# A change to a kernel

A Trainium2 kernel in raw Bass. Each change is traced through the code before it is run; then its result is given, and at the end why.

## The inputs

From the reference program:

~~~python
D_MODEL = 1024
BATCH = 1
SEQ = 512
DEPTH = 1
MIX_WIDTH = D_MODEL
ATT_WIDTH = MIX_WIDTH // 2
ATT_HEAD_DIM = 64
ATT_HEADS = ATT_WIDTH // ATT_HEAD_DIM
ROT_DIM = ATT_HEAD_DIM // 4
ROPE_THETA = 500000.0
MOBA_BLOCK = 256
MOBA_TOPK = 3
Q_CHUNK = 128
MLSTM_WIDTH = MIX_WIDTH - ATT_WIDTH
MLSTM_HEADS = 4
MLSTM_HEAD_DIM = MLSTM_WIDTH // MLSTM_HEADS
MLSTM_CHUNK = 64
CONV_WIDTH = 4
NORM_EPS = 1e-6
IN_SPLITS = (ATT_WIDTH,) * 4 + (MLSTM_WIDTH,) * 5 + (MLSTM_HEADS,) * 2
kernel_name = 'hybrid_moba_mlstm_block'
_drawn_inputs = setup_inputs
def setup_inputs(seed: int = 0) -> dict:
    key = jax.random.key(seed)
    ks = jax.random.split(key, 12)
    f32 = jnp.float32
    nrm = lambda k, shape: jax.random.normal(k, shape, f32)
    in_cols = sum(IN_SPLITS)
    return {
        'x': nrm(ks[0], (BATCH, SEQ, D_MODEL)),
        'pre_norm_g': 1.0 + 0.05 * nrm(ks[1], (DEPTH, D_MODEL)),
        'w_in': nrm(ks[2], (DEPTH, D_MODEL, in_cols)) * D_MODEL ** -0.5,
        'mlstm_i_bias': 0.1 * nrm(ks[3], (DEPTH, MLSTM_HEADS)),
        'mlstm_f_bias': jnp.linspace(3.0, 6.0, MLSTM_HEADS, dtype=f32)[None, :] + 0.01 * nrm(ks[4], (DEPTH, MLSTM_HEADS)),
        'conv_w': nrm(ks[5], (DEPTH, CONV_WIDTH, 2 * MLSTM_WIDTH)) * CONV_WIDTH ** -0.5,
        'conv_b': 0.01 * nrm(ks[6], (DEPTH, 2 * MLSTM_WIDTH)),
        'attn_out_g': 1.0 + 0.05 * nrm(ks[7], (DEPTH, ATT_WIDTH)),
        'mlstm_out_g': 1.0 + 0.05 * nrm(ks[8], (DEPTH, MLSTM_WIDTH)),
        'w_out': nrm(ks[9], (DEPTH, MIX_WIDTH, D_MODEL)) * MIX_WIDTH ** -0.5,
        'post_norm_g': 1.0 + 0.05 * nrm(ks[10], (DEPTH, D_MODEL)),
    }
def setup_inputs(seed=0):
    import zlib
    import numpy as np
    out = dict(_drawn_inputs(seed))
    spreads = {}
    factors = {'mlstm_i_bias': 200.0, 'conv_b': 8.0, 'mlstm_out_g': 12.237, 'attn_out_g': 3.435}
    for name, (base, spread) in spreads.items():
        noise = np.random.default_rng([zlib.crc32(name.encode()), seed]).standard_normal(out[name].shape)
        drawn = base * np.exp(spread * noise) if base else spread * noise
        out[name] = jnp.asarray(drawn.astype(out[name].dtype))
    for name, factor in factors.items():
        out[name] = (out[name] * factor).astype(out[name].dtype)
    return out
~~~

## The kernel

This version passes the check below. Parts that the changes do not touch are left out, as marked.

~~~python
from contextlib import ExitStack
import numpy as np
import concourse.bass as bass
from concourse import mybir
F32 = mybir.dt.float32
F32R = mybir.dt.float32r
ALU = mybir.AluOpType
ACT = mybir.ActivationFunctionType
P = 128
SEQ = 512
D = 1024
NT = SEQ // P
NK = D // P
AW = 512
AH, DH = 8, 64
MH, MD = 4, 128
MV = MD + 2
ROT = DH // 4
HALF = ROT // 2
KCONV = 4
EPS = 1e-6
FAR = -1e30
BIG = 3e38
Q_SCALE = DH ** -0.5
K_SCALE = MD ** -0.5
AQ, AK, AV, AZ, MQ, MK, MVC, MO, MZ, MG = (AW * i for i in range(10))
SLOTS = [("in", "cols", k, MVC) for k in range(NK)]
for _h in range(MH):
    for _c in (MQ, MK):
        SLOTS += [("in", "heads", k, _c + _h * MD) for k in (0, 4)]
for _c in (AZ, AK, AV, AQ, MZ, MO):
    SLOTS += [("in", "cols", k, _c) for k in range(NK)]
for _r in (4, 0):
    SLOTS += [("out", "cols", _r + k, c * AW) for c in range(2) for k in range(4)]
S_MV, S_QK, S_AZ, S_AK, S_AV, S_AQ, S_MZ, S_MO, S_OM, S_OA = 0, 8, 24, 32, 40, 48, 56, 64, 72, 80
NSLOT = len(SLOTS)
RAW = 4
RING = 8
AHEAD = 6
X_AFTER = {3: 1, 5: 2, 7: 3}
R_PRE, R_AG, R_MG, R_CB, R_CW, R_END = 0, 8, 12, 16, 24, 56
F_E, F_U, F_ACC, F_PM, F_END = 0, 5120, 6152, 7176, 8200
F_X = 0
F_SC, F_SM, F_P, F_YA, F_XR, F_Y = 0, 1024, 2048, 3072, 4096, 6144
R_QK, R_MV, R_P = 0, 4096, 8256
R_KT, R_V, R_QT, R_PT, R_SIZE = 0, 4096, 8192, 12288, 14336
E_AT = [0, 2048, 3584, 4608]
P_AT = [0, 512, 896, 1152]
NU = NT * AH
U_AZ, U_AK, U_AV, U_AQ, U_MZ, U_MO, U_OM = 12, 16, 20, 24, 28, 32, 36
UNIT_SLOT = {3: S_QK, 15: S_AK, 19: S_AV, 23: S_AQ, 27: S_MZ, 31: S_MO, 35: S_OM, 42: S_OM + 4, 43: S_OA}
UNIT_SLOT.update({4 + n: S_QK + 2 * n + 2 for n in range(2 * MH)})
HEAD_AT = (S_QK + 8, S_QK + 12, S_QK + 17, S_QK + 22)
PE_ST = {HEAD_AT[h] + j: (h, j) for h in range(MH) for j in range(NT)}
PE_PV = {HEAD_AT[h] + NT + q: (h, q) for h in range(MH) for q in range(2)}
LAG_T, LAG_PV = 2, 3
EVENTS = {}
PRIORITY = ("q_T", "z_part", "om", "oa", "cut", "ya", "ya_sq", "ya_ms", "ya_gate", "z", "om_out", "y", "y_ms", "y_fin", "turn")
def _event(step, kind, *what):
    EVENTS.setdefault(step, []).append((kind, what))
_event(0, "q_T", 2)
_event(1, "q_T", 3)
Z_END = [0] + [3 * n - 1 for n in range(1, 2 * NT)]
for _n in range(1, 2 * NT):
    for _k in range(NK):
        _event(Z_END[_n] - 2 + _k // 3, "z_part", _n, _k)
        if _n in (NT - 1, 2 * NT - 1):
            _event(Z_END[_n] - 2 + _k // 3, "cut", (S_MO if _n == NT - 1 else S_OM) + _k)
    _event(Z_END[_n], "z", _n)
OM_START = Z_END[-1] + 1
for _n in range(2 * NT):
    for _k in range(4):
        _event(OM_START + _n, "om", _n, _k)
        if _n // 2 == NT - 1:
            _event(OM_START + _n, "cut", S_OA + 4 * (_n % 2) + _k)
    _event(OM_START + _n, "om_out", _n)
TURNS = [(Z_END[NT + _t] + 1, "ym", _t) for _t in range(NT)]
TURNS += [(OM_START + 1, "ya", 0), (OM_START + 2, "ya", 1), (AH * 3 + LAG_PV + 4, "ya", 2), (AH * 4 + LAG_PV + 2, "ya", 3)]
for _n, _turn in enumerate(TURNS):
    _event(_turn[0], "turn", _n)
OA_STEPS = ((30,) * 4 + (32,) * 4, (35,) * 4 + (36,) * 4, (37,) * 4 + (38,) * 4, (39,) * 8)
for _i, _steps in enumerate(OA_STEPS):
    _s = AH * _i + AH - 1 + LAG_PV
    _late = int(_i < NT - 1)
    _event(_s, "ya", _i)
    _event(_s + _late, "ya_sq", _i)
    _event(_s + 1 + _late, "ya_ms", _i)
    _event(_s + 2 + _late, "ya_gate", _i)
    for _k in range(8):
        _event(_steps[_k], "oa", _i, _k)
        if _k % 4 == 3:
            _event(_steps[_k], "y", _i, _k // 4)
    _event(_steps[-1] + 1, "y_ms", _i)
    _event(_steps[-1] + 2, "y_fin", _i)
STEPS = max(EVENTS) + 1
for _s in EVENTS:
    EVENTS[_s].sort(key=lambda e: PRIORITY.index(e[0]))
def _sharers():
    users, where, last, now = [("z", 0)], {}, {0: ("q", 0), 1: ("q", 1)}, 1
    for s in range(STEPS):
        starts = {"z_part": "z", "om": "om", "oa": "oa"}
        for kind, what in EVENTS.get(s, ()):
            if kind in starts and what[-1] % (NK if kind == "z_part" else 4) == 0:
                users.append((starts[kind], 2 * what[0] + what[1] // 4 if kind == "oa" else what[0]))
        users += [(kind, what[0]) for kind, what in EVENTS.get(s, ()) if kind == "turn"]
    for user in users:
        at = 1 - now
        if user[0] != "turn":
            now = at
        where[user] = (at, last[at])
        last[at] = user
    return where
SHARED = _sharers()
def unit(u):
    return NT - 1 - u // AH, u % AH
def build(nc, x, pre_g, w_in, i_bias, f_bias, conv_w, conv_b, attn_g, mlstm_g, w_out, post_g, rope, out):
    with ExitStack() as ctx:
        def sb(name, shape, dt=F32):
            return ctx.enter_context(nc.sbuf_tensor(name, shape, dt))
        def sem(name):
            return ctx.enter_context(nc.semaphore(name))
        xT_hi = sb("xT_hi", [P, NK, SEQ], F32R)
        xT_lo = sb("xT_lo", [P, NK, SEQ], F32R)
        w_raw = sb("w_raw", [P, RAW, AW])
        w_hi = sb("w_hi", [P, RING, AW], F32R)
        w_lo = sb("w_lo", [P, RING, AW], F32R)
        farena = sb("farena", [P, F_END])
        rarena = sb("rarena", [P, R_SIZE], F32R)
        silu_az = sb("silu_az", [P, NT, AW])
        gy = sb("gy", [P, 2, NT, AW])
        post = sb("post", [P, D])
        tmp = sb("tmp", [P, 2, AW])
        rbc = sb("rbc", [P, SEQ])
        junk = sb("junk", [P, D], mybir.dt.bfloat16)
        ident = sb("ident", [P, P])
        ones = sb("ones", [P, P])
        causal = sb("causal", [P, SEQ])
        causalT = sb("causalT", [P, P])
        rope_sb = sb("rope_sb", [P, NT, 2 * ROT])
        rtmp = sb("rtmp", [P, 2, AH * ROT])
        prow = sb("prow", [R_AG, P])
        prow2 = sb("prow2", [R_END - R_AG, P])
        pcol = sb("pcol", [P, R_END])
        wg_raw = sb("wg_raw", [P, NK, 8])
        wg_hi = sb("wg_hi", [P, NK, 32], F32R)
        wg_lo = sb("wg_lo", [P, NK, 32], F32R)
        bias8 = sb("bias8", [P, 8])
        bias32 = sb("bias32", [P, 32])
        bcol = sb("bcol", [16, 2])
        aT = sb("aT", [P, NT, 16])
        emt = sb("emt", [P, NT, MH])
        ssx = sb("ssx", [P, NT])
        msx = sb("msx", [P, NT])
        rx = sb("rx", [P, NT])
        mhalf = sb("mhalf", [P, NT])
        bns = sb("bns", [P, 2, 6])
        mva = sb("mva", [P, 2, 2])
        den = sb("den", [P, 2])
        iden = sb("iden", [P, 2])
        vs1 = sb("vs1", [P, 2])
        vs2 = sb("vs2", [P, 2])
        vr = sb("vr", [P, 2])
        hsc = sb("hsc", [P, 2])
        mx = sb("mx", [P, NU])
        rsum = sb("rsum", [P, NU])
        rrec = sb("rrec", [P, NU])
# ... lines 167 to 172 left out
        bank = [ctx.enter_context(nc.psum_tensor(f"bank{i}", [P, 512], F32)) for i in range(8)]
        def f_part(at, *shape):
            n = int(np.prod(shape))
            v = farena[:, at:at + n]
            return v if len(shape) == 1 else v.rearrange("p (a b) -> p a b", a=shape[0]) if len(shape) == 2 \
                else v.rearrange("p (a b c) -> p a b c", a=shape[0], b=shape[1])
        def r_part(at, *shape):
            n = int(np.prod(shape))
            v = rarena[:, at:at + n]
            return v if len(shape) == 1 else v.rearrange("p (a b) -> p a b", a=shape[0]) if len(shape) == 2 \
                else v.rearrange("p (a b c) -> p a b c", a=shape[0], b=shape[1])
        x_sb = f_part(F_X, NT, D)
# ... lines 185 to 193 left out
        pm_lo = r_part(R_P + 2560, 2, 1280)
        gate, ym = gy[:, 0], gy[:, 1]
        rows = [gy[0:16, i // 4, i % 4, :] for i in range(8)]
        gate_rows = gy[0:32, 1, 2, :]
# ... lines 198 to 202 left out
        prob = f_part(F_P, 2, SEQ)
        ya = f_part(F_YA, 2, AW)
        xr = f_part(F_XR, 2, D)
        yb = f_part(F_Y, 2, D)
        yg = (tmp[:].rearrange("p a c -> p (a c)"), f_part(F_SM, D))
        kT_hi = r_part(R_KT, 4, SEQ)
        kT_lo = r_part(R_KT + 4 * SEQ, 4, SEQ)
        v_hl = r_part(R_V, NT * AH, 2 * DH)
        qT = r_part(R_QT, 2 * NT, AW)
        pT = r_part(R_PT, 4, SEQ)
        g_dram = nc.dram_tensor("g_rows", (16, SEQ), F32, kind="Internal").ap()
# ... lines 214 to 322 left out
        def projected(eng, p):
            if p in UNIT_SLOT:
                eng.wait_ge(w_used, UNIT_SLOT[p])
            else:
                eng.wait_ge(proj_ps, sum(1 for q in range(p + 1) if q not in UNIT_SLOT))
        def shared(kind, n):
            return bank[SHARED[kind, n][0]]
        def turn_tile(n):
            step, kind, i = TURNS[n]
            return (0, i) if kind == "ym" else (4, NT - 1 - i)
        def store(sp, i):
            t = NT - 1 - i
            for c in range(2):
                cols = slice(c * AW, (c + 1) * AW)
                sp.wait_ge(out_ready, 2 * i + c + 1)
                sp.dma_start(out[0, t * P:(t + 1) * P, cols], xr[:, i % 2, cols]).then_inc(out_done[i], 16)
# ... lines 339 to 341 left out
            def load_x(t):
                sp.dma_start(x_sb[:, t, :], x2[t * P:(t + 1) * P, :]).then_inc(x_in[t], 16)
# ... lines 344 to 380 left out
        def _(g):
            def rows_of(p):
                return p.rearrange("o (c p) -> (o c) p", p=P)
# ... lines 384 to 409 left out
            def rsqrt(dst, src):
                return g.tensor_tensor(dst, src, mhalf[:, 0:src.shape[1]], ALU.pow)
# ... lines 412 to 424 left out
            def pm_low(n):
                h, j = n // NT, n % NT
                w = SEQ - P * j
                g.wait_ge(pm_hi_done, n + 1)
                part = (slice(None), h % 2, slice(P_AT[j], P_AT[j] + w))
                g.tensor_tensor(pm_lo[part], pm[:, n % 2, 0:w], pm_hi[part].bitcast(F32), ALU.subtract)\
                    .then_inc(pm_lo_done, 1)
# ... lines 432 to 437 left out
            def z_gate(n):
                t = n - NT
                g.wait_ge(z_done, n + 1)
                g.tensor_tensor(gate[:, t, :], gate[:, t, :], tmp[:, t % 2, :], ALU.mult).then_inc(gate_mul, 1)
                g.wait_ge(gate_mul, t + 1)
                if t == 0:
                    g.wait_ge(ym_done, 2 * MH)
                g.tensor_tensor(ym[:, t, :], ym[:, t, :], gate[:, t, :], ALU.mult).then_inc(ym_gated, 1)
            for s in range(STEPS):
                for kind, what in EVENTS.get(s, ()):
                    i = what[0]
                    if kind == "z" and i >= NT:
                        z_gate(i)
                    elif kind == "ya_ms":
                        g.wait_ge(msa_done, i + 1)
                        rsqrt(ra[:, i:i + 1], msa[:, i:i + 1]).then_inc(ra_done, 1)
                    elif kind == "y_ms":
                        g.wait_ge(msy_done, i + 1)
                        rsqrt(ry[:, i:i + 1], msy[:, i:i + 1]).then_inc(ry_done, 1)
        def az_evac(a, t):
            projected(a, U_AZ + t)
            a.activation(silu_az[:, t, :], bank[t][:], ACT.Silu, scale=rx[:, t:t + 1]).then_inc(az_done, 1)
        def z_evac(a, n):
            t = n % NT
            projected(a, U_MZ + n)
            if n >= NT + 2:
                a.wait_ge(gate_mul, t - 1)
            a.activation(gate[:, t, :] if n < NT else tmp[:, t % 2, :], shared("z", n)[:],
                         ACT.Silu if n < NT else ACT.Sigmoid, scale=rx[:, t:t + 1]).then_inc(z_done, 1)
        def om_evac(a, n):
            t, c = n // 2, n % 2
            projected(a, U_OM + n)
            a.wait_ge(turn_ps, t + 1)
            a.wait_ge(ym_gated, t + 1)
            a.activation(y_mlstm[:, c, t, :], shared("om", n)[:], ACT.Copy).then_inc(om_done, 1)
        def kt_high(a, t):
            a.wait_ge(kt_ps, t + 1)
            a.activation(kT_hi[:, :, t * P:(t + 1) * P], bank[6 + t % 2][:].rearrange("p (k c) -> p k c", k=4),
                         ACT.Copy).then_inc(kt_hi, 1)
        @block.scalar
        def _(a):
            links = [0]
            def link(ins):
                links[0] += 1
                ins.then_inc(achain, 1)
                a.wait_ge(achain, links[0])
            def cut(n):
                if n >= NSLOT:
                    return
                a.wait_ge(raw_in[n % RAW], 16 * (n // RAW + 1))
                if n >= RING:
                    a.wait_ge(w_used, n - RING + 1)
                a.activation(w_hi[:, n % RING, :], w_raw[:, n % RAW, :], ACT.Copy).then_inc(w_hi_done, 1)
            def x_hi(n):
                t, j = n // 2, n % 2
                a.wait_ge(xt_scaled, n + 1)
                a.activation(xT_hi[:, 4 * j:4 * j + 4, t * P:(t + 1) * P],
                             tmp[:, n % 2, :].rearrange("p (k c) -> p k c", k=4), ACT.Copy).then_inc(xt_hi, 1)
            def x_squares(t):
                if t:
                    a.wait_ge(ssx_done, t)
                a.wait_ge(x_in[t], 16 if t else 32)
                a.activation(junk[:], x_sb[:, t, :], ACT.Square, accum_out=ssx[:, t:t + 1]).then_inc(ssx_done, 1)
            def mv_high(t):
                projected(a, t)
                a.wait_ge(rx_done, 1)
                a.activation(mv_hi[:, t, :, 0:MD], bank[t][:].rearrange("p (h d) -> p h d", h=MH), ACT.Copy,
                             scale=rx[:, t:t + 1]).then_inc(mv_hi_done, 1)
            x_hi(0)
            cut(0)
            x_hi(1)
            for n in range(1, NK):
                cut(n)
            x_hi(2)
            x_hi(3)
# ... lines 513 to 522 left out
            for n in range(RING, RING + 4):
                cut(n)
            a.wait_ge(fgate_ps, 1)
            a.wait_ge(bcol_done, 1)
# ... lines 527 to 532 left out
            def decays(j):
                a.wait_ge(g_masked, j + 1)
                for h in range(MH):
                    a.activation(decay[j][:, h, :], decay[j][:, h, :], ACT.Exp,
                                 bias=aT[:, j, 4 * j + h:4 * j + h + 1]).then_inc(decay_done, 1)
            def conv_silu(n):
                a.wait_ge(conv_done, n + 1)
                a.activation(cacc[:, n % 2, :], cacc[:, n % 2, :], ACT.Silu).then_inc(silu_done, 1)
                a.wait_ge(silu_done, n + 1)
                if n >= 4:
                    a.wait_ge(st_ps, 4 * (n // 2 - 1))
                a.activation(qk_hi[:, n % 4, :], cacc[:, n % 2, :], ACT.Copy).then_inc(qk_hi_done, 1)
            def pm_high(n):
                h, j = n // NT, n % NT
                w = SEQ - P * j
                a.wait_ge(pm_done, n + 1)
                if h >= 2:
                    a.wait_ge(mpv_ps, 2 * (h - 1))
                a.activation(pm_hi[:, h % 2, P_AT[j]:P_AT[j] + w], pm[:, n % 2, 0:w], ACT.Copy).then_inc(pm_hi_done, 1)
            for b in range(S_QK, S_AV):
                if b == S_AK:
                    for t in range(NT):
                        az_evac(a, t)
                if b == S_QK:
                    cut(b + AHEAD - 2)
                    cut(b + AHEAD - 1)
                cut(b + AHEAD)
                if b == S_QK + 6:
                    a.wait_ge(aT_done, 1)
                    a.activation(emt[:], bank[6][:, 0:NT * 32].rearrange("p (t c) -> p t c", t=NT)[:, :, 16:16 + MH],
                                 ACT.Exp).then_inc(emt_done, 1)
                if b in (S_QK + 6, S_QK + 7):
                    for j in range(2):
                        decays(2 * (b - S_QK - 6) + j)
                if b % 2 == 1 and S_QK + 3 <= b < S_QK + 3 + 4 * MH:
                    conv_silu((b - S_QK - 3) // 2)
                if b in PE_ST:
                    h, j = PE_ST[b]
                    pm_high(h * NT + j)
            for b in range(S_AV, S_MZ):
                if b == S_AV:
                    for t in range(NT):
                        projected(a, U_AK + t)
                        a.activation(keys[:, t, :], bank[t][:], ACT.Copy, scale=rx[:, t:t + 1]).then_inc(k_raw, 1)
                if b == S_AQ:
                    for t in range(NT):
                        projected(a, U_AV + t)
                        a.activation(v_hl[:, t * AH:(t + 1) * AH, 0:DH], bank[t][:].rearrange("p (h d) -> p h d", h=AH),
                                     ACT.Copy, scale=rx[:, t:t + 1]).then_inc(v_hi_done, 1)
                cut(b + AHEAD)
                if S_AV + 2 <= b < S_AV + 6:
                    kt_high(a, b - S_AV - 2)
            def q_copy(i):
                t = NT - 1 - i
                projected(a, U_AQ + i)
                a.activation(queries[:, i, :], bank[i][:], ACT.Copy, scale=rx[:, t:t + 1]).then_inc(q_raw, 1)
            def q_high(i):
                a.wait_ge(qt_ps, i + 1)
                a.activation(qT[:, 2 * i, :], bank[4 + i][:], ACT.Copy).then_inc(qt_hi, 1)
            def turn_high(n):
                k, t = turn_tile(n)
                a.wait_ge(turn_scaled, n + 1)
                projected(a, U_MO + t)
                a.activation(xT_hi[:, k:k + 4, t * P:(t + 1) * P], turned[:, n % 2, :].rearrange("p (k c) -> p k c", k=4),
                             ACT.Copy).then_inc(turn_hi, 1)
            squares = {"ya": 0, "y": 0}
            def junk_free():
                a.wait_ge(ssx_done, NT)
                for kind, done in (("ya", ssa_done), ("y", ssy_done)):
                    if squares[kind]:
                        a.wait_ge(done, squares[kind])
            q_copy(0)
            q_copy(1)
            cut(S_MZ + AHEAD)
            q_copy(2)
            cut(S_MZ + AHEAD + 1)
            q_copy(3)
            q_high(0)
            q_high(1)
            z_evac(a, 0)
            for s in range(STEPS):
                if s < NU:
                    n = (unit(s)[0] + 1) * P
                    a.wait_ge(masked, s + 1)
                    if s >= 2:
                        a.wait_ge(pt_ps, s - 1)
                    a.activation(prob[:, s % 2, 0:n], sm[:, s % 2, 0:n], ACT.Exp, scale=-1.0, bias=mx[:, s:s + 1],
                                 accum_out=rsum[:, s:s + 1]).then_inc(prob_done, 1)
                for kind, what in EVENTS.get(s, ()):
                    if kind == "z":
                        z_evac(a, *what)
                    elif kind == "om_out":
                        om_evac(a, *what)
                u = s - LAG_T
                if 0 <= u < NU:
                    n = (unit(u)[0] + 1) * P
                    a.wait_ge(pt_ps, u + 1)
                    if u >= 2:
                        a.wait_ge(pv_ps, u - 1)
                    a.activation(pT[:, 2 * (u % 2), 0:n], bank[4 + u % 2][:, 0:n], ACT.Copy).then_inc(pt_hi, 1)
                for kind, what in EVENTS.get(s, ()):
                    i = what[0]
                    if kind == "q_T":
                        q_high(i)
                    elif kind == "cut":
                        cut(i)
                    elif kind == "turn":
                        turn_high(i)
                    elif kind == "ya_sq":
                        a.wait_ge(ya_done, i + 1)
                        junk_free()
                        squares["ya"] += 1
                        a.activation(junk[:, 0:AW], ya[:, i % 2, :], ACT.Square,
                                     accum_out=ssa[:, i:i + 1]).then_inc(ssa_done, 1)
                    elif kind == "y":
                        i, c = what
                        a.wait_ge(y_done, 2 * i + c + 1)
                        junk_free()
                        squares["y"] += 1
                        a.activation(junk[:, 0:AW], yb[:, i % 2, c * AW:(c + 1) * AW], ACT.Square,
                                     accum_out=ssy[:, 2 * i + c:2 * i + c + 1]).then_inc(ssy_done, 1)
        @block.vector
        def _(v):
            links = [0]
            def link(ins):
                links[0] += 1
                ins.then_inc(vchain, 1)
                v.wait_ge(vchain, links[0])
            def f32(ap):
                return ap.bitcast(F32)
            def cut(n):
                if n >= NSLOT:
                    return
                v.wait_ge(w_hi_done, n + 1)
                v.tensor_tensor(w_lo[:, n % RING, :], w_raw[:, n % RAW, :], f32(w_hi[:, n % RING, :]),
                                ALU.subtract).then_inc(w_lo_done, 1)
            def scaled(dst, src, row):
                return v.tensor_tensor(dst.rearrange("p (k c) -> p k c", k=4), src.rearrange("p (k c) -> p k c", k=4),
                                       pcol[:, row:row + 4].unsqueeze(2).to_broadcast([P, 4, P]), ALU.mult)
            def mv_low(t):
                v.wait_ge(mv_hi_done, t + 1)
                v.wait_ge(mv_ones, 2)
                v.scalar_tensor_tensor(out=mv_lo[:, t, :, 0:MD], in0=bank[t][:].rearrange("p (h d) -> p h d", h=MH),
                                       scalar=rx[:, t:t + 1], in1=f32(mv_hi[:, t, :, 0:MD]), op0=ALU.mult,
                                       op1=ALU.subtract).then_inc(mv_lo_done, 1)
            v.wait_ge(par_ps, 1)
            v.tensor_copy(pcol[:, 0:R_AG], bank[3][:, 0:R_AG]).then_inc(par_done, 1)
            v.wait_ge(par_done, 1)
            def x_scale(n):
                v.wait_ge(xt_ps, n + 1)
                if n >= 2:
                    v.wait_ge(xt_lo, n - 1)
                scaled(tmp[:, n % 2, :], bank[4 + n % 4][:], R_PRE + 4 * (n % 2)).then_inc(xt_scaled, 1)
            def x_low(n):
                t, j = n // 2, n % 2
                part = (slice(None), slice(4 * j, 4 * j + 4), slice(t * P, (t + 1) * P))
                v.wait_ge(xt_hi, n + 1)
                v.tensor_tensor(xT_lo[part], tmp[:, n % 2, :].rearrange("p (k c) -> p k c", k=4), f32(xT_hi[part]),
                                ALU.subtract).then_inc(xt_lo, 1)
            def x_cut(t):
                for n in (2 * t, 2 * t + 1):
                    x_scale(n)
                for n in (2 * t, 2 * t + 1):
                    x_low(n)
            x_scale(0)
            x_scale(1)
            x_low(0)
            for n in range(4):
                cut(n)
            x_low(1)
            for n in range(4, NK):
                cut(n)
            x_cut(1)
            x_cut(2)
            v.wait_ge(wg_in, 16)
            v.wait_ge(bias_in, 32)
            for q in range(2):
                raw = wg_raw[:, :, 4 * q:4 * q + 4].unsqueeze(2).to_broadcast([P, NK, NT, MH])
                hi = wg_hi[:, :, 16 * q:16 * q + 16].rearrange("p k (j h) -> p k j h", j=NT)
                lo = wg_lo[:, :, 16 * q:16 * q + 16].rearrange("p k (j h) -> p k j h", j=NT)
                link(v.tensor_copy(hi, raw))
                v.tensor_tensor(lo, raw, f32(hi), ALU.subtract).then_inc(wg_done, 1)
                v.tensor_copy(bias32[:, 16 * q:16 * q + 16].rearrange("p (j h) -> p j h", j=NT),
                              bias8[:, 4 * q:4 * q + 4].unsqueeze(1).to_broadcast([P, NT, MH])).then_inc(bias32_done, 1)
            x_cut(3)
            v.wait_ge(par2_ps, 1)
            v.tensor_copy(pcol[:, R_AG:], bank[3][:, 0:R_END - R_AG]).then_inc(par_done, 1)
            v.wait_ge(ssx_done, NT)
            v.tensor_scalar(msx[:], ssx[:], 1.0 / D, EPS, ALU.mult, ALU.add).then_inc(msx_done, 1)
            v.wait_ge(rx_done, 1)
            for t in range(NT):
                v.tensor_scalar(rbc[:, t * P:(t + 1) * P], ident[:], rx[:, t:t + 1], None,
                                ALU.mult).then_inc(diag_done, 1)
            for t in range(NT - 1):
                mv_low(t)
            cut(RING)
            cut(RING + 1)
            v.wait_ge(rbc_ps, 1)
            v.tensor_copy(rbc[:], bank[7][:]).then_inc(rbc_done, 1)
# ... lines 732 to 739 left out
            v.wait_ge(bcol_done, 1)
            cut(RING + 2)
            cut(RING + 3)
            v.wait_ge(fgate_ps, 1)
            v.tensor_scalar(rows[6], rows[6], bcol[:, 0:1], None, ALU.add).then_inc(igate_done, 1)
# ... lines 745 to 762 left out
            def conv_in(n):
                u = upad[:, n % 2, :]
                projected(v, 4 + n)
                v.wait_ge(rbc_done, 1)
                if n >= 2:
                    v.wait_ge(conv_done, n - 1)
                v.tensor_tensor(u[:, KCONV - 1:KCONV - 1 + SEQ], bank[n % 4][:], rbc[:], ALU.mult).then_inc(u_done, 1)
# ... lines 770 to 785 left out
            def qk_low(n):
                v.wait_ge(qk_hi_done, n + 1)
                v.tensor_tensor(qk_lo[:, n % 4, :], cacc[:, n % 2, :], f32(qk_hi[:, n % 4, :]),
                                ALU.subtract).then_inc(qk_lo_done, 1)
            def weighted(h, j):
                n = h * NT + j
                w = SEQ - P * j
                v.wait_ge(st_ps, n + 1)
                v.wait_ge(decay_done, MH * NT)
                if n >= 2:
                    v.wait_ge(pm_lo_done, n - 1)
                v.scalar_tensor_tensor(out=pm[:, n % 2, 0:w], in0=bank[4 + n % 2][:, 0:w], scalar=K_SCALE,
                                       in1=decay[j][:, h, :], op0=ALU.mult, op1=ALU.mult).then_inc(pm_done, 1)
# ... lines 799 to 816 left out
            def head_norm(n):
                h, t0 = n // 2, 2 * (n % 2)
                pv = bank[6 + n % 2][:, 0:2 * MV].rearrange("p (t c) -> p t c", t=2)
                v.wait_ge(vr_done, n + 1)
                link(v.tensor_tensor(hsc[:], vr[:], iden[:], ALU.mult))
                for q in range(2):
                    ins = v.tensor_scalar(ym[:, t0 + q, h * MD:(h + 1) * MD], pv[:, q, 0:MD], mva[:, q, 0:1],
                                          hsc[:, q:q + 1], ALU.subtract, ALU.mult)
                ins.then_inc(ym_done, 1)
            for b in range(S_QK, S_AV):
                if b == S_QK:
                    cut(b + AHEAD - 2)
                    cut(b + AHEAD - 1)
                cut(b + AHEAD)
                if b == S_QK + 2:
                    v.wait_ge(gcol_ps, 1)
                    v.tensor_copy(aT[:], bank[6][:, 0:NT * 32].rearrange("p (t c) -> p t c", t=NT)[:, :, 0:16])\
                        .then_inc(aT_done, 1)
                if b % 2 == 1 and b < S_AZ:
                    conv_in((b - S_QK) // 2)
                if b in PE_ST:
                    weighted(*PE_ST[b])
                if b % 2 == 1 and b < S_AZ:
                    conv((b - S_QK) // 2)
                if b % 2 == 0 and S_QK + 4 <= b < S_QK + 4 + 4 * MH:
                    qk_low((b - S_QK - 4) // 2)
                if b - 1 in PE_PV:
                    head_norm(2 * PE_PV[b - 1][0] + PE_PV[b - 1][1])
                if b in PE_PV:
                    head_stats(2 * PE_PV[b][0] + PE_PV[b][1])
            def rope(buf, t):
                xs = buf.rearrange("p (h d) -> p h d", h=AH)
                ra_, rb = (rtmp[:, q, :].rearrange("p (h d) -> p h d", h=AH) for q in range(2))
                def table(at, n):
                    return rope_sb[:, t, at:at + n].unsqueeze(1).to_broadcast([P, AH, n])
                v.tensor_tensor(ra_, xs[:, :, 0:ROT], table(0, ROT), ALU.mult)
                v.tensor_tensor(rb[:, :, 0:HALF], xs[:, :, HALF:ROT], table(ROT, HALF), ALU.mult)
                link(v.tensor_tensor(rb[:, :, HALF:ROT], xs[:, :, 0:HALF], table(ROT + HALF, HALF), ALU.mult))
                return v.tensor_tensor(xs[:, :, 0:ROT], ra_, rb, ALU.add)
            def kt_low(t):
                part = (slice(None), slice(None), slice(t * P, (t + 1) * P))
                v.wait_ge(kt_hi, t + 1)
                v.tensor_tensor(kT_lo[part], bank[6 + t % 2][:].rearrange("p (k c) -> p k c", k=4), f32(kT_hi[part]),
                                ALU.subtract).then_inc(kt_lo, 1)
            v.wait_ge(rope_in, 16)
            for b in range(S_AV, S_MZ):
                if b == S_AQ:
                    for t in range(NT):
                        part = v_hl[:, t * AH:(t + 1) * AH]
                        v.wait_ge(v_hi_done, t + 1)
                        v.scalar_tensor_tensor(out=part[:, :, DH:], in0=bank[t][:].rearrange("p (h d) -> p h d", h=AH),
                                               scalar=rx[:, t:t + 1], in1=f32(part[:, :, 0:DH]), op0=ALU.mult,
                                               op1=ALU.subtract).then_inc(v_lo_done, 1)
                cut(b + AHEAD)
                if S_AV <= b < S_AV + 4:
                    t = b - S_AV
                    v.wait_ge(k_raw, t + 1)
                    if t:
                        v.wait_ge(k_roped, t)
                    rope(keys[:, t, :], t).then_inc(k_roped, 1)
                if S_AV + 2 <= b < S_AV + 6:
                    kt_low(b - S_AV - 2)
            def q_rope(i):
                v.wait_ge(q_raw, i + 1)
                v.wait_ge(k_roped, NT)
                if i:
                    v.wait_ge(q_roped, i)
                rope(queries[:, i, :], NT - 1 - i).then_inc(q_roped, 1)
            def q_low(i):
                v.wait_ge(qt_hi, i + 1)
                v.tensor_tensor(qT[:, 2 * i + 1, :], bank[4 + i][:], f32(qT[:, 2 * i, :]),
                                ALU.subtract).then_inc(qt_lo, 1)
            def turn(n):
                k, t = turn_tile(n)
                part = (slice(None), slice(k, k + 4), slice(t * P, (t + 1) * P))
                v.wait_ge(turn_ps, n + 1)
                if n >= 2:
                    v.wait_ge(turn_lo, n - 1)
                scaled(turned[:, n % 2, :], shared("turn", n)[:], R_MG if TURNS[n][1] == "ym" else R_AG).then_inc(turn_scaled, 1)
                v.wait_ge(turn_hi, n + 1)
                v.tensor_tensor(xT_lo[part], turned[:, n % 2, :].rearrange("p (k c) -> p k c", k=4), f32(xT_hi[part]),
                                ALU.subtract).then_inc(turn_lo, 1)
            q_rope(0)
            q_rope(1)
            cut(S_MZ + AHEAD)
            q_low(0)
            cut(S_MZ + AHEAD + 1)
            q_rope(2)
            q_rope(3)
            q_low(1)
            for s in range(STEPS):
                if s < NU:
                    n = (unit(s)[0] + 1) * P
                    v.wait_ge(score_ps, s + 1)
                    if s >= 2:
                        v.wait_ge(prob_done, s - 1)
                    v.tensor_tensor_reduce(sm[:, s % 2, 0:n], bank[2 + s % 2][:, 0:n], causal[:, SEQ - n:], -Q_SCALE,
                                           BIG, ALU.add, ALU.min, mx[:, s:s + 1]).then_inc(masked, 1)
                u = s - LAG_T
                if 0 <= u < NU:
                    n = (unit(u)[0] + 1) * P
                    v.wait_ge(pt_hi, u + 1)
                    v.tensor_tensor(pT[:, 2 * (u % 2) + 1, 0:n], bank[4 + u % 2][:, 0:n],
                                    f32(pT[:, 2 * (u % 2), 0:n]), ALU.subtract).then_inc(pt_lo, 1)
                for kind, what in EVENTS.get(s, ()):
                    i = what[0]
                    if kind == "q_T":
                        q_low(i)
                    elif kind == "cut":
                        cut(i)
                    elif kind == "turn":
                        turn(i)
                    elif kind == "ya":
                        v.wait_ge(pv_ps, AH * (i + 1))
                        link(v.reciprocal(rrec[:, AH * i:AH * i + AH], rsum[:, AH * i:AH * i + AH]))
                        yv = ya[:, i % 2, :].rearrange("p (h d) -> p h d", h=AH)
                        for q in range(2):
                            link(v.tensor_reduce(yv[:, 4 * q:4 * q + 4, :],
                                                 bank[6 + q][:].rearrange("p (h a d) -> p h d a", h=4, a=2),
                                                 mybir.AxisListType.X, ALU.add))
                        v.tensor_tensor(yv, yv,
                                        rrec[:, AH * i:AH * i + AH].unsqueeze(2).to_broadcast([P, AH, DH]),
                                        ALU.mult).then_inc(ya_done, 1)
                    elif kind == "ya_ms":
                        v.wait_ge(ssa_done, i + 1)
                        v.tensor_scalar(msa[:, i:i + 1], ssa[:, i:i + 1], 1.0 / AW, EPS, ALU.mult, ALU.add)\
                            .then_inc(msa_done, 1)
                    elif kind == "ya_gate":
                        v.wait_ge(ra_done, i + 1)
                        v.scalar_tensor_tensor(out=ya[:, i % 2, :], in0=ya[:, i % 2, :], scalar=ra[:, i:i + 1],
                                               in1=silu_az[:, NT - 1 - i, :], op0=ALU.mult, op1=ALU.mult)\
                            .then_inc(ya_gated, 1)
                    elif kind == "y":
                        i, c = what
                        cols = slice(c * AW, (c + 1) * AW)
                        v.wait_ge(oa_ps, 2 * i + c + 1)
                        v.wait_ge(om_done, 2 * NT)
                        if i >= 2:
                            v.wait_ge(ssy_done, 2 * (i - 1))
                        v.tensor_tensor(yb[:, i % 2, cols], shared("oa", 2 * i + c)[:], y_mlstm[:, c, NT - 1 - i, :],
                                        ALU.add).then_inc(y_done, 1)
                        v.wait_ge(y_done, 2 * i + c + 1)
                        v.wait_ge(post_in, 16)
                        if i == 0:
                            v.wait_ge(gate_mul, NT)
                        elif i == 1:
                            v.wait_ge(prob_done, NU)
                        else:
                            v.wait_ge(out_ready, 2 * (i - 1))
                        v.tensor_tensor(yg[i % 2][:, cols], yb[:, i % 2, cols], post[:, cols],
                                        ALU.mult).then_inc(y_gained, 1)
                    elif kind == "y_ms":
                        v.wait_ge(ssy_done, 2 * i + 2)
                        link(v.tensor_tensor(msy[:, i:i + 1], ssy[:, 2 * i:2 * i + 1], ssy[:, 2 * i + 1:2 * i + 2],
                                             ALU.add))
                        v.tensor_scalar(msy[:, i:i + 1], msy[:, i:i + 1], 1.0 / D, EPS, ALU.mult, ALU.add)\
                            .then_inc(msy_done, 1)
                    elif kind == "y_fin":
                        v.wait_ge(ry_done, i + 1)
                        v.wait_ge(xr_in[i], 16)
                        v.wait_ge(y_gained, 2 * i + 2)
                        for c in range(2):
                            cols = slice(c * AW, (c + 1) * AW)
                            v.scalar_tensor_tensor(out=xr[:, i % 2, cols], in0=yg[i % 2][:, cols],
                                                   scalar=ry[:, i:i + 1], in1=xr[:, i % 2, cols], op0=ALU.mult,
                                                   op1=ALU.add).then_inc(out_ready, 1)
        @block.tensor
        def _(pe):
            def product(o, hi, lo, m_hi, m_lo, start, stop):
                pe.matmul(o, hi, m_hi, start=start, stop=False)
                pe.matmul(o, hi, m_lo, start=False, stop=False)
                return pe.matmul(o, lo, m_hi, start=False, stop=stop)
            def x_part(k, t):
                cols = slice(t * P, (t + 1) * P)
                return xT_hi[:, k, cols], xT_lo[:, k, cols]
            def w_part(n, cols=slice(0, AW)):
                return w_hi[:, n % RING, cols], w_lo[:, n % RING, cols]
            pe.wait_ge(ident_done, 1)
            pe.wait_ge(par_in, 16)
            pe.transpose(bank[3][:, 0:R_AG], prow[:], ident[0:R_AG, 0:R_AG]).then_inc(par_ps, 1)
            def turn_x(t):
                for n in (2 * t, 2 * t + 1):
                    j = n % 2
                    pe.wait_ge(x_in[t], 16 if t else 32)
                    if n >= 4:
                        pe.wait_ge(xt_scaled, n - 3)
                    for k in range(4):
                        mm = pe.transpose(bank[4 + n % 4][:, k * P:(k + 1) * P],
                                          x_sb[:, t, (4 * j + k) * P:(4 * j + k + 1) * P], ident[:])
                    mm.then_inc(xt_ps, 1)
            def mv_part(t, ks):
                for k in ks:
                    pe.wait_ge(xt_lo, 2 * t + 1 + k // 4)
                    pe.wait_ge(w_lo_done, k + 1)
                    mm = product(bank[t][:], *x_part(k, t), *w_part(k), k == 0, k == NK - 1)
                    if t == NT - 1:
                        mm.then_inc(w_used, 1)
                    elif k == NK - 1:
                        mm.then_inc(proj_ps, 1)
            turn_x(0)
# ... lines 1017 to 1048 left out
            def by_slot(n, k, nk, part, free):
                pe.wait_ge(w_lo_done, n + 1)
                for t in range(NT):
                    if k == 0:
                        free(t)
                    mm = product(bank[t][:], *part(k, t), *w_part(n), k == 0, k == nk - 1)
                    if k == nk - 1 and t < NT - 1:
                        mm.then_inc(proj_ps, 1)
                mm.then_inc(w_used, 1)
            def gate_cols():
                pe.wait_ge(grows_done, 1)
                for t in range(NT):
                    pe.transpose(bank[6][:, 32 * t:32 * t + 16], rows[5][:, t * P:(t + 1) * P], ident[0:16, 0:16])
                    mm = pe.transpose(bank[6][:, 32 * t + 16:32 * t + 32], rows[0][:, t * P:(t + 1) * P],
                                      ident[0:16, 0:16])
                mm.then_inc(gcol_ps, 1)
            def head_scores(h, j):
                n, q, kk = h * NT + j, 2 * (h % 2), 2 * (h % 2) + 1
                pe.wait_ge(qk_lo_done, 2 * h + 2)
                if n < 2:
                    pe.wait_ge(grows_done, 1)
                else:
                    pe.wait_ge(pm_done, n - 1)
                src = slice(j * P, (j + 1) * P)
                product(bank[4 + n % 2][:, 0:SEQ - j * P], qk_hi[:, kk, src], qk_lo[:, kk, src],
                        qk_hi[:, q, j * P:], qk_lo[:, q, j * P:], True, True).then_inc(st_ps, 1)
            def head_values(h, half):
# ... lines 1076 to 1078 left out
                if n == 0:
                    pe.wait_ge(emt_done, 1)
                elif n == 1:
                    pe.wait_ge(rbc_done, 1)
                else:
# ... lines 1084 to 1091 left out
            def mlstm(b):
                if b in PE_ST:
                    head_scores(*PE_ST[b])
                if b in PE_PV:
                    head_values(*PE_PV[b])
# ... lines 1097 to 1133 left out
            def shared_free(kind, n):
                before, m = SHARED[kind, n][1]
                pe.wait_ge({"q": q_raw, "z": z_done, "om": om_done, "oa": y_done, "turn": turn_scaled}[before], m + 1)
            def z_part(n, k):
                t, slot = n % NT, S_MZ + NK * (n // NT) + k
                if t == 0:
                    pe.wait_ge(w_lo_done, slot + 1)
                if k == 0:
                    shared_free("z", n)
                mm = product(shared("z", n)[:], *x_part(k, t), *w_part(slot), k == 0, k == NK - 1)
                if t == NT - 1:
                    mm.then_inc(w_used, 1)
                elif k == NK - 1:
                    mm.then_inc(proj_ps, 1)
            def om_part(n, k):
                t, slot = n // 2, S_OM + 4 * (n % 2) + k
                pe.wait_ge(turn_lo, t + 1)
                pe.wait_ge(w_lo_done, slot + 1)
                if k == 0:
                    shared_free("om", n)
                mm = product(shared("om", n)[:], *x_part(k, t), *w_part(slot), k == 0, k == 3)
                if t == NT - 1:
                    mm.then_inc(w_used, 1)
                elif k == 3:
                    mm.then_inc(proj_ps, 1)
            def turn_q(i):
                pe.wait_ge(q_roped, i + 1)
                pe.wait_ge(kt_lo, NT)
                for k in range(4):
                    mm = pe.transpose(bank[4 + i][:, k * P:(k + 1) * P], queries[:, i, k * P:(k + 1) * P], ident[:])
                mm.then_inc(qt_ps, 1)
            def turn(n):
                step, kind, i = TURNS[n]
                pe.wait_ge(ym_gated if kind == "ym" else ya_gated, i + 1)
                shared_free("turn", n)
                src = ym[:, i] if kind == "ym" else ya[:, i % 2]
                for k in range(4):
                    mm = pe.transpose(shared("turn", n)[:, k * P:(k + 1) * P], src[:, k * P:(k + 1) * P], ident[:])
                mm.then_inc(turn_ps, 1)
            def oa(i, k):
                c, kk = k // 4, k % 4
                pe.wait_ge(turn_lo, NT + i + 1)
                pe.wait_ge(w_lo_done, S_OA + k + 1)
                if kk == 0:
                    shared_free("oa", 2 * i + c)
                mm = product(shared("oa", 2 * i + c)[:], *x_part(4 + kk, NT - 1 - i), *w_part(S_OA + k), kk == 0,
                             kk == 3)
                if kk == 3:
                    mm.then_inc(oa_ps, 1)
            for k in range(4):
                z_part(0, k)
            turn_q(0)
            for k in range(4, NK):
                z_part(0, k)
            turn_q(1)
            for s in range(STEPS):
                events = EVENTS.get(s, ())
                if s < NU:
                    t, h = unit(s)
                    i, n, half = s // AH, (t + 1) * P, slice(DH * (h % 2), DH * (h % 2 + 1))
                    pe.wait_ge(qt_lo, i + 1)
                    if s < 2:
# ... lines 1196 to 1202 left out
                if 0 <= u < NU:
# ... lines 1204 to 1212 left out
                    mm.then_inc(pt_ps, 1)
                for kind, what in events:
                    if kind == "z_part":
                        z_part(*what)
                    elif kind == "om":
                        om_part(*what)
                    elif kind == "oa":
                        oa(*what)
                u = s - LAG_PV
                if 0 <= u < NU:
                    t, h = unit(u)
# ... lines 1224 to 1227 left out
                    if h == 0 and u:
                        pe.wait_ge(ya_done, u // AH)
                    for j in range(t + 1):
                        cols = slice(j * P, (j + 1) * P)
                        for q in range(2):
                            mm = pe.matmul(bank[6 + h // 4][:, h % 4 * P:(h % 4 + 1) * P], pT[:, 2 * (u % 2) + q, cols],
                                           v_hl[:, j * AH + h, :], start=j + q == 0, stop=j == t and q == 1)
                    mm.then_inc(pv_ps, 1)
                for kind, what in events:
                    if kind == "q_T":
                        turn_q(*what)
                    elif kind == "turn":
                        turn(*what)
_INS = ["x", "pre_norm_g", "w_in", "mlstm_i_bias", "mlstm_f_bias", "conv_w", "conv_b", "attn_out_g", "mlstm_out_g",
        "w_out", "post_norm_g"]
def rope_table():
    inv = np.power(np.float32(500000.0), -np.arange(HALF, dtype=np.float32) * np.float32(2.0) / np.float32(ROT))
    ang = np.arange(SEQ, dtype=np.float32)[:, None] * inv.astype(np.float32)[None, :]
    cos, sin = np.cos(ang), np.sin(ang)
    return np.concatenate([cos, cos, -sin, sin], axis=1).astype(np.float32)
def kernel(**inputs):
    import concourse.bacc as _bacc
    from concourse.bass_utils import run_bass_kernel_spmd as _run
    nc = _bacc.Bacc("TRN2", target_bir_lowering=False, num_devices=1)
    arrays = {f"in_{n}": np.ascontiguousarray(inputs[n]) for n in _INS}
    arrays["in_rope"] = rope_table()
    args = [nc.dram_tensor(n, a.shape, mybir.dt.from_np(a.dtype), kind="ExternalInput").ap() for n, a in arrays.items()]
    args.append(nc.dram_tensor("out_y", (1, SEQ, D), F32, kind="ExternalOutput").ap())
    build(nc, *args)
    r = _run(nc, [arrays], core_ids=[0])
    return r.results[0]["out_y"]
~~~

## The check

Each version is built for the chip and then run in the instruction-level simulator with its race detector on. The run must end, and the outputs must be finite and agree with the reference within bounds. A version can fail by a data race, a semaphore race, a deadlock, NaN or inf, wrong values, a read of memory that it has not written, or a refusal by the build. The simulator fills memory that was never written with NaN and refuses most reads of bytes that still belong to an earlier tile. The race detector takes semaphore waits and drains, with what follows from them, as order. Queue order serves between TensorE's matmuls and transposes, except in the row-tile case below; on another engine it does not order a compute instruction's write after an earlier compute instruction's read, whatever the distance. It also counts as data races, when nothing orders them, two engines on one PSUM bank and 32-partition quadrant, reads included; two matmuls from different row tiles of one tiling mode into one bank and quadrant; and two Pool instructions in which different Q7 cores both read or both write the same 16 partitions, the cores being counted from each operand's start partition. A wait on an engine's compute instruction covers its earlier compute instructions. Most reads of SBUF or PSUM bytes last written under another tensor's name are refused, padding included.

## Change 1, to the kernel above

~~~diff
--- before.py
+++ after.py
@@ -55,7 +55,7 @@
 PE_PV = {HEAD_AT[h] + NT + q: (h, q) for h in range(MH) for q in range(2)}
 LAG_T, LAG_PV = 2, 3
 EVENTS = {}
-PRIORITY = ("q_T", "z_part", "om", "oa", "cut", "ya", "ya_sq", "ya_ms", "ya_gate", "z", "om_out", "y", "y_ms", "y_fin", "turn")
+PRIORITY = ("q_T", "z_part", "om", "oa", "cut", "ya", "ya_sq", "ya_ms", "ya_gate", "z", "om_out", "y", "y_ms", "y_fin", "turn_cut", "turn")
 def _event(step, kind, *what):
     EVENTS.setdefault(step, []).append((kind, what))
 _event(0, "q_T", 2)
@@ -74,10 +74,11 @@
         if _n // 2 == NT - 1:
             _event(OM_START + _n, "cut", S_OA + 4 * (_n % 2) + _k)
     _event(OM_START + _n, "om_out", _n)
-TURNS = [(Z_END[NT + _t] + 1, "ym", _t) for _t in range(NT)]
-TURNS += [(OM_START + 1, "ya", 0), (OM_START + 2, "ya", 1), (AH * 3 + LAG_PV + 4, "ya", 2), (AH * 4 + LAG_PV + 2, "ya", 3)]
+TURNS = [(Z_END[NT + _t] + 2, "ym", _t) for _t in range(NT)]
+TURNS += [(OM_START + 3, "ya", 0), (OM_START + 5, "ya", 1), (AH * 3 + LAG_PV + 4, "ya", 2), (AH * 4 + LAG_PV + 2, "ya", 3)]
 for _n, _turn in enumerate(TURNS):
     _event(_turn[0], "turn", _n)
+    _event(_turn[0] + (_n < len(TURNS) - 1), "turn_cut", _n)
 OA_STEPS = ((30,) * 4 + (32,) * 4, (35,) * 4 + (36,) * 4, (37,) * 4 + (38,) * 4, (39,) * 8)
 for _i, _steps in enumerate(OA_STEPS):
     _s = AH * _i + AH - 1 + LAG_PV
@@ -619,6 +620,9 @@
                     a.activation(prob[:, s % 2, 0:n], sm[:, s % 2, 0:n], ACT.Exp, scale=-1.0, bias=mx[:, s:s + 1],
                                  accum_out=rsum[:, s:s + 1]).then_inc(prob_done, 1)
                 for kind, what in EVENTS.get(s, ()):
+                    if kind == "turn_cut":
+                        turn_high(*what)
+                for kind, what in EVENTS.get(s, ()):
                     if kind == "z":
                         z_evac(a, *what)
                     elif kind == "om_out":
@@ -636,8 +640,6 @@
                         q_high(i)
                     elif kind == "cut":
                         cut(i)
-                    elif kind == "turn":
-                        turn_high(i)
                     elif kind == "ya_sq":
                         a.wait_ge(ya_done, i + 1)
                         junk_free()
@@ -912,6 +914,9 @@
                         v.wait_ge(prob_done, s - 1)
                     v.tensor_tensor_reduce(sm[:, s % 2, 0:n], bank[2 + s % 2][:, 0:n], causal[:, SEQ - n:], -Q_SCALE,
                                            BIG, ALU.add, ALU.min, mx[:, s:s + 1]).then_inc(masked, 1)
+                for kind, what in EVENTS.get(s, ()):
+                    if kind == "turn_cut":
+                        turn(*what)
                 u = s - LAG_T
                 if 0 <= u < NU:
                     n = (unit(u)[0] + 1) * P
@@ -924,8 +929,6 @@
                         q_low(i)
                     elif kind == "cut":
                         cut(i)
-                    elif kind == "turn":
-                        turn(i)
                     elif kind == "ya":
                         v.wait_ge(pv_ps, AH * (i + 1))
                         link(v.reciprocal(rrec[:, AH * i:AH * i + AH], rsum[:, AH * i:AH * i + AH]))
~~~

### Trace

1. The hunks in order.
   - `PRIORITY` gains `"turn_cut"`. It is used only as a sort key.
   - `TURNS` moves the ym turns from `Z_END+1` to `Z_END+2`, and the first two ya turns from `OM_START+1`, `+2` to `+3`, `+5`. Each turn gets a `turn_cut` event one step later, the last one in the same step. `SHARED`, and so the use of banks 0 and 1, is recomputed from this.
   - ScalarE: `turn_high` runs on `turn_cut` after the exp and before `z_evac`/`om_evac`; the old branch goes.
   - VectorE: `turn` runs on `turn_cut` after the masked reduce and before the `pT` subtract; the old branch goes.
   - Buffers touched in time only: `turned`, `xT_hi`, `xT_lo`, `ya`, `ym`. No shape or space changes.

2. The numbers. `Z_END` = 0,2,5,8,11,14,17,20 and `OM_START` = 21. Turns were at 12,15,18,21,22,23,31,37 and are now at 13,16,19,22,24,26,31,37. Cuts fall at 14,17,20,23,25,27,32,37. `STEPS` is still 42, set by `y_fin` 3 at 41. `_event(..., "turn_cut", _n)` gives `what` = `(n,)`, so `turn(*what)` and `turn_high(*what)` get one integer. `PRIORITY.index` finds the new kind, and `_sharers` takes only `kind == "turn"`, so cuts add no users there.

3. `SHARED` by hand. z starts fall at 0,3,6,9,12,15,18 for n=1..7, om n at 21+n, oa at 30,32,35,36,37,38,39,39.
   - z4 bank 0 and z5 bank 1. turn0 (13): bank 0 after z4. z6 (15): bank 0 after turn0.
   - turn1 (16): bank 1 after z5. z7 (18): bank 1 after turn1. turn2 (19): bank 0 after z6.
   - om0 (21): bank 0 after turn2. om1 (22): bank 1 after z7. turn3 (22): bank 0 after om0. om2 (23): bank 0 after turn3.
   - om3 (24): bank 1 after om1. turn4 (24): bank 0 after om2. om4 (25): bank 0 after turn4. om5 (26): bank 1 after om3. turn5 (26): bank 0 after om4. om6 (27): bank 0 after turn5. om7: bank 1 after om5.
   - oa0 (30): bank 0 after om6. turn6 (31): bank 1 after om7. oa1 (32): bank 1 after turn6. oa2: 0, oa3: 1, oa4 (37): bank 0 after oa2. turn7 (37): bank 1 after oa3. oa5 (38): bank 1 after turn7.

   PE issues in the same order: within a step the z/om/oa parts precede `turn(*what)`. Each user waits for the previous reader through `shared_free`, with count m+1 on a semaphore that one engine raises in order. A TensorE write against a VectorE or ScalarE read on one bank would be a collision, but each pair has its wait.

4. Can PE stall on `turn_scaled` while VectorE waits for PE? The tight cases are om2, om4, om6 and oa1, which run in the very step of the cut.
   - Step 23: PE issues score 23 before `om_part(2,0)`, which waits `turn_scaled >= 4`. VectorE at 23 waits `score_ps >= 24` and `prob_done >= 22`, reduces, then enters `turn(3)`: `turn_ps >= 4` comes from the end of PE step 22. Then `scaled(...)` raises `turn_scaled` with no further PE need, and PE goes on.
   - PE's own turn3 needs `om_done >= 1`, from ScalarE step 21, after om0 on PE at 21. om0 needs `turn_lo >= 1`, VectorE step 14.
   - Steps 25 and 27 repeat this with `om_done >= 3` (ScalarE 23) and `om_done >= 5` (ScalarE 25).
   - Step 32: no score wait remains; turn6 ran on PE at 31 with `ya_gated >= 3` from VectorE step 29. These four release.

5. Can VectorE and ScalarE block one another? VectorE in `turn(n)` waits `turn_hi >= n+1`. ScalarE, in the same step s, first waits `masked >= s+1`, which VectorE has already raised because its reduce precedes the turn, then `pt_ps >= s-1`. That count covers units through s-2. The exact PE transpose lag lies in omitted lines, but either a lag of 1 or of 2 puts that transpose at PE step s at latest, ahead of the z/om/oa parts. It needs `prob` of an earlier step and a bank freed by an earlier subtract. Then `turn_high` waits `turn_scaled`, already raised, and `projected(U_MO+t)`. For t=0 that is the z4 count, PE step 11; for t=3 it is `w_used >= S_OM`, PE step 20, before turn3's cut at 23. No cycle appears.

6. The last turn, whose cut has no delay. VectorE at the start of step 37 waits `turn_ps >= 8`. PE at 37 must first do `oa(2,0..3)`: `turn_lo >= 7` (VectorE 32), `y_done >= 3` (VectorE 35), and weights cut at steps 27 and 28. Then turn7 needs `ya_gated >= 4`, which `ya_gate` gives at 8·3+7+3+2 = 36, and `y_done >= 4`, from `("y",1,1)` at 36. Nothing of VectorE's step 37 after the turn is needed. ScalarE's step 36 square waits `y_done` 4, also given at 36. Moving `turn(7)` ahead of `y(2,0)` therefore does no harm.

7. Does a later turn let `ya` be overwritten under the transpose? turn4 reads `ya[:, 0]` on PE at 24, and `("ya",2)` writes the same half on VectorE at 26. No direct wait stands in the `ya` branch. VectorE's `turn(4)` at step 25 waits `turn_ps >= 5`, however, and that semaphore is on the last of the transposes, so the write at 26 follows. turn5 reads `ya[:, 1]` at 26, its cut is at 27, and `("ya",3)` writes at 34. turn6 reads half 0, with no later writer. The margin has shrunk to one step, but the order is real.

8. `ym` and `y_mlstm`. The definition of `y_mlstm` is in omitted lines; it may share `gy`. `om_evac(n)` carries `turn_ps >= n//2+1` and `ym_gated`, independent of steps: om0 at 21 against turn0 at 13, and om6 at 27 against turn3 at 22. Had the turn been later than its evacuation there would be a hang; it is not.

9. `xT` and `turned`. Consumers: `om_part(n)` waits `turn_lo >= n//2+1`: om0 at 21 needs cut 14, om6 at 27 needs cut 23. `oa(i)` waits `turn_lo >= 5+i`: 30 against 25, 35 against 27, 37 against 32, 39 against 37. The overwritten `xT` columns had their last z reads counted by `projected(U_MO+t)`, which reaches VectorE's `xT_lo` write through `turn_hi`. `turned[:, n%2]` is reused after `turn_lo >= n-1`; that subtract itself followed `turn_hi`, so both readers are done. The VectorE same-engine read of `turned` follows `turn_hi`, which implies `turn_scaled`. Where `turned` lies is not printed; turn7 kept its step 37 and turn6 slid only from 31 to 32, so a new overlap is not shown.

10. Cuts of weights. ScalarE cuts at 27 and 28 wait `w_used >= 73+k`, which `om_part(6,k)` raises once om6 starts; om6 needs `turn_scaled >= 6`, given by VectorE before its own cut in step 27. `turn_high(5)` precedes those cuts on ScalarE, so the subtract also completes. `ya_done >= 3` at PE step 27 comes from VectorE step 26, whose `pv_ps >= 24` PE meets at 26 before issuing turn5.

11. Weighing. No race, cycle or stale read follows from the printed lines. The riskiest access is turn4's read of `ya[:, 0]` two steps before its rewrite, closed by `v.wait_ge(turn_ps, n + 1)` at step 25. Next is om2/om4/om6 reusing bank 0 in the cut's own step, closed by the reduce and `scaled` needing only the score already issued. What remains uncertain is the omitted placement of `turned` and the PE lag lines. The forecast is a pass.

Verdict before the run: it passes the check (chance of passing: 90 in 100).

### Result

The version passed the check.

## Why change 1 passed

A near version deadlocked:

~~~text
DeadlockException: Deadlock detected!
simulate(): machine quiescent with 18 timeline(s) still parked — deadlock:
  Core 0: PE waits for DVE, DVE waits for ACT, ACT waits for PE.
  Core 0: PE is stuck at I-4105 (Matmult, kernel.py:987): turn_scaled (Sem174) is 3 and must be 
~~~

From that version to this one:

~~~diff
--- before.py
+++ after.py
@@ -621,4 +621,7 @@
                                  accum_out=rsum[:, s:s + 1]).then_inc(prob_done, 1)
                 for kind, what in EVENTS.get(s, ()):
+                    if kind == "turn_cut":
+                        turn_high(*what)
+                for kind, what in EVENTS.get(s, ()):
                     if kind == "z":
                         z_evac(a, *what)
@@ -638,6 +641,4 @@
                     elif kind == "cut":
                         cut(i)
-                    elif kind == "turn_cut":
-                        turn_high(i)
                     elif kind == "ya_sq":
                         a.wait_ge(ya_done, i + 1)
@@ -914,4 +915,7 @@
                     v.tensor_tensor_reduce(sm[:, s % 2, 0:n], bank[2 + s % 2][:, 0:n], causal[:, SEQ - n:], -Q_SCALE,
                                            BIG, ALU.add, ALU.min, mx[:, s:s + 1]).then_inc(masked, 1)
+                for kind, what in EVENTS.get(s, ()):
+                    if kind == "turn_cut":
+                        turn(*what)
                 u = s - LAG_T
                 if 0 <= u < NU:
@@ -926,6 +930,4 @@
                     elif kind == "cut":
                         cut(i)
-                    elif kind == "turn_cut":
-                        turn(i)
                     elif kind == "ya":
                         v.wait_ge(pv_ps, AH * (i + 1))
~~~

The tightest place is an om product that reuses bank 0 in the very step of the cut before it. `_sharers` puts om2 after turn 3, so at step 23 PE in `shared_free` needs `turn_scaled` 4.

In the near version VectorE called `turn(3)` only after the `pT` subtract, which waits `pt_hi` 22. ScalarE raises that after `om_evac(a, 2)`, and `om_evac` waits through `projected` for om2 itself. PE waits for VectorE, VectorE for ScalarE, ScalarE for PE, as the message says. Its `turn_scaled` of 3 names this turn; the VectorE and ScalarE waits are likely `pt_hi` and om2's `proj_ps`, since the message does not name them.

Here VectorE runs `turn(*what)` straight after the masked reduce. That reduce needs `score_ps` 24, issued by PE before the om parts, and `prob_done` 22. `scaled(...)` therefore raises `turn_scaled` without waiting for this step's `pt_hi`, and om2 goes on. Steps 25 and 27 repeat this for om4 and om6.

The deciding rule comes from the code: each engine takes its waits in program order, so the releasing instruction must not stand behind a wait that depends on the released one.

On a chip. No chip run of this version is shown, and a pass in the simulator leaves that open.

The trace in hindsight. The forecast was right. Step 4 decided it: after the reduce, `scaled(...)` raises `turn_scaled` "with no further PE need". Step 5 supports it, though it rests partly on left-out lines for the PE transpose lag, and neither step spells out the ring through `om_evac` and `pt_hi`.

Step 10 is false in saying of the cuts "at 27 and 28" that `om_part(6,k)` raises their `w_used`: om6 raises 73 to 76, for step 27; step 28 needs 77 to 80, raised by `om_part(7,k)`. The conclusion holds. Step 6 also names one step too many: `oa(2,0..3)` reads slots 80 to 83, all cut at step 27, and the weights cut at step 28 are not needed there; its conclusion stands too.

The pass settles, for the simulator, the doubts about the placement of `turned` and the PE lag.

To carry over. When a bank's release is moved later, into the step that reuses the bank, check that on the releasing engine it stands before every wait that depends, through another engine, on the reusing product.
